# A change to a kernel

A Trainium2 kernel in raw Bass. Each change is traced through the code before it is run; then its result is given, and at the end why.

## The inputs

From the reference program:

~~~python
D_MODEL = 1024
BATCH = 1
SEQ = 256
DEPTH = 1
POOL_WINDOWS = (2, 4, 8, 16)
POOL_WIDTH = D_MODEL // 2
POOL_GROUP = POOL_WIDTH // len(POOL_WINDOWS)
HEAD_DIM = 64
ATTN_GROUPS = ((128, 1), (512, 4), (2048, 16))
HEADS_PER_GROUP = 4
N_HEADS = HEADS_PER_GROUP * len(ATTN_GROUPS)
ATTN_WIDTH = N_HEADS * HEAD_DIM
ATTN_OUT_WIDTH = HEADS_PER_GROUP * HEAD_DIM
ATTN_BLOCK = 128
ROT_DIM = HEAD_DIM // 4
ROPE_THETA = 500000.0
N_BRANCHES = 2
IN_WIDTH = POOL_WIDTH + 3 * ATTN_WIDTH + N_BRANCHES * D_MODEL
N_EXPERTS = 32
TOP_K = 4
D_EXPERT = D_MODEL
SWIGLU_ALPHA = 1.702
SWIGLU_LIMIT = 7.0
MOE_BLOCK = 256
DN_ALPHA = (2.0 * DEPTH) ** 0.25
DN_BETA = (8.0 * DEPTH) ** -0.25
LN_EPS = 1e-5
NEG_INF = -1e30
kernel_name = "hybrid_pool_dilated_attn_moe_deepnorm_adaln"
_drawn_inputs = setup_inputs
def setup_inputs(seed: int = 0) -> dict:
    key = jax.random.key(seed)
    ks = jax.random.split(key, 26)
    nrm = lambda k, shape, s: jax.random.normal(k, shape, jnp.float32) * s
    Dd, L = D_MODEL, DEPTH
    G = len(POOL_WINDOWS)
    x = jax.random.normal(ks[0], (BATCH, SEQ, Dd), jnp.float32)
    c = jax.random.normal(ks[1], (BATCH, Dd), jnp.float32)
    offs = jax.random.randint(ks[2], (BATCH, 1), 0, 4096, jnp.int32)
    positions = (jnp.arange(SEQ, dtype=jnp.int32)[None, :] + offs).astype(jnp.int32)
    return {
        "x": x,
        "c": c,
        "positions": positions,
        "w_ada": nrm(ks[3], (L, Dd, 6 * Dd), 0.1 * Dd ** -0.5),
        "b_ada": nrm(ks[4], (L, 6 * Dd), 0.01),
        "w_in": nrm(ks[5], (L, Dd, IN_WIDTH), Dd ** -0.5),
        "pool_w": nrm(ks[6], (L, G, POOL_GROUP, POOL_GROUP), POOL_GROUP ** -0.5),
        "pool_scale": 1.0 + nrm(ks[7], (L, POOL_WIDTH), 0.1),
        "w_pool_out": nrm(ks[8], (L, POOL_WIDTH, Dd), POOL_WIDTH ** -0.5),
        "w_attn_out": nrm(ks[9], (L, ATTN_OUT_WIDTH, Dd), ATTN_OUT_WIDTH ** -0.5),
        "w_o": nrm(ks[10], (L, Dd, Dd), DN_BETA * Dd ** -0.5),
        "ln1_g": 1.0 + nrm(ks[11], (L, Dd), 0.02),
        "ln1_b": nrm(ks[12], (L, Dd), 0.02),
        "w_router": nrm(ks[13], (L, Dd, N_EXPERTS), Dd ** -0.5),
        "b_router": nrm(ks[14], (L, N_EXPERTS), 0.01),
        "w_gate": nrm(ks[15], (L, N_EXPERTS, Dd, D_EXPERT), Dd ** -0.5),
        "b_gate": nrm(ks[16], (L, N_EXPERTS, D_EXPERT), 0.01),
        "w_up": nrm(ks[17], (L, N_EXPERTS, Dd, D_EXPERT), Dd ** -0.5),
        "b_up": nrm(ks[18], (L, N_EXPERTS, D_EXPERT), 0.01),
        "w_down": nrm(ks[19], (L, N_EXPERTS, D_EXPERT, Dd), DN_BETA * D_EXPERT ** -0.5),
        "b_down": nrm(ks[20], (L, N_EXPERTS, Dd), 0.01),
        "ln2_g": 1.0 + nrm(ks[21], (L, Dd), 0.02),
        "ln2_b": nrm(ks[22], (L, Dd), 0.02),
    }
def setup_inputs(seed=0):
    import zlib
    import numpy as np
    out = dict(_drawn_inputs(seed))
    spreads = {}
    factors = {'b_router': 3.385,
     'b_gate': 22.614,
     'b_up': 33.017,
     'b_down': 8.0,
     'ln2_g': 7.593,
     'ln2_b': 7.795}
    for name, (base, spread) in spreads.items():
        noise = np.random.default_rng([zlib.crc32(name.encode()), seed]).standard_normal(out[name].shape)
        drawn = base * np.exp(spread * noise) if base else spread * noise
        out[name] = __import__('jax').numpy.asarray(drawn.astype(out[name].dtype))
    for name, factor in factors.items():
        out[name] = (out[name] * factor).astype(out[name].dtype)
    return out
~~~

## The kernel

This version passes the check below. Parts that the changes do not touch are left out, as marked.

~~~python
import math
from contextlib import ExitStack
import numpy as np
import concourse.bass as bass
from concourse import mybir
F32 = mybir.dt.float32
BF16 = mybir.dt.bfloat16
I32 = mybir.dt.int32
U32 = mybir.dt.uint32
ALU = mybir.AluOpType
ACT = mybir.ActivationFunctionType
AX = mybir.AxisListType
P = 128
D = 1024
S = 256
NT = S // P
KT = D // P
HALF = 512
# ... lines 19 to 21 left out
HEAD_DIM = 64
GROUPS = ((128, 1), (512, 4), (2048, 16))
NG = len(GROUPS)
HEAD_SLOTS = 4
# ... lines 26 to 29 left out
NE = 32
TOP_K = 4
CAP = 64
# ... lines 33 to 35 left out
DN_ALPHA = 2.0 ** 0.25
# ... lines 37 to 43 left out
BODY = 4
# ... lines 45 to 56 left out
C_IDENT, C_PERM, C_TRI = 0, 128, 256
# ... lines 58 to 99 left out
def layer_kernel(nc, x, c, positions, w_ada, b_ada, w_in, pool_w, pool_scale, w_pool_out, w_attn_out, w_o,
# ... lines 101 to 103 left out
    with ctx:
        def sb(name, shape, dt=F32):
            return ctx.enter_context(nc.sbuf_tensor(name, shape, dt))
        def sem(name):
            return ctx.enter_context(nc.semaphore(name))
        ring = sb("ring", [P, SLOTS * SLOT])
        const = sb("const", [P, N_CONST])
        x_tok = sb("x_tok", [P, NT, D])
        ln_tok = sb("ln_tok", [P, NT * D])
        feat_region = sb("feat_region", [P, KT * S])
        pool_region = sb("pool_region", [P, 2048])
        gate_region = sb("gate_region", [P, 4096])
        attn_region = sb("attn_region", [P, 704])
# ... lines 117 to 123 stand in the diff
            return a if dt is F32 else a.bitcast(dt)
        late = FRONT_SLOTS * SLOT
# ... lines 126 to 136 left out
        xn = ln_tok[:, :].rearrange("p (t n) -> p t n", t=NT)
        u2 = xn
# ... lines 139 to 141 left out
        ln_rows = pool_region[:, :].rearrange("p (r n) -> p r n", r=2)
        gates = gate_region[:, :].rearrange("p (j t) -> p j t", j=2 * KT)
        pool_tmp = gates[:, 12:16, :]
# ... lines 145 to 156 stand in the diff
        row_max, row_sum, row_inv = small[:, 72:74], small[:, 74:76], small[:, 76:78]
        pool_scale_c = small[:, 78:82]
        most_f, most_all = small[:, 82:83], small[:, 83:84]
        most_i = small[:, 84:85].bitcast(I32)
# ... lines 161 to 165 left out
        top_n, top_s, top_r = (view(attn_region, 120 + 2 * k, 2) for k in range(3))
        terms = view(attn_region, 128, NT * TOP_K * NE).rearrange("p (t k e) -> p t k e", t=NT, k=TOP_K)
# ... lines 168 to 174 stand in the diff
        y = view(gate_region, 3072, HALF)
        gate_min = view(gate_region, 3584, HALF)
        x_sel = view(feat_region, 0, HALF).rearrange("p (k r) -> p k r", k=KT)
        h = view(feat_region, 1024, HALF)
# ... lines 179 to 184 left out
        gate2_halves = view(row_region, 512, HALF)
        pick_bias = view(attn_region, 0, 64, BF16, parts=96).rearrange("p (b r) -> p b r", b=2)
        late_rank = view(attn_region, 648, 2).rearrange("p (t r) -> p t r", t=NT)
        scaled_ident = view(acc_region, 0, P)
        y_late = x_tok[:, 0, 0:HALF]
        ident = const[:, C_IDENT:C_IDENT + P]
        ranks = const[:, C_RANKS:C_RANKS + CAP]
        one = const[:, C_ONE:C_ONE + 1]
        eps = const[:, C_EPS:C_EPS + 1]
        bank = [ctx.enter_context(nc.psum_tensor(f"bank{b}", [P, HALF], F32)) for b in range(8)]
        T_BANKS = (4, 0, 1)
        G_BANK, U_BANK, Y_BANK, M_BANK = bank[4], bank[5], bank[6], bank[7]
        def slot(s):
            return ring[:, s * SLOT:(s + 1) * SLOT]
        ADA_BANK, COL_BANK = bank[4], bank[5]
# ... lines 200 to 227 left out
        def expert_source(expert, k):
            rows = expert_rows[k // 2][bass.ds(expert * D + HALF * (k % 2), HALF), :]
            return rows.rearrange("(p k) n -> p k n", k=4)
        def feature_cols(k):
            return slice(HALF * (k // 4) + k % 4, HALF * (k // 4 + 1), 4)
        ld_x, ld_c, ld_const, ld_masks = [sem("ld_x0"), sem("ld_x1")], sem("ld_c"), sem("ld_const"), sem("ld_masks")
        ld_b_ada, ld_pos, ld_pool, ld_bias = sem("ld_b_ada"), sem("ld_pos"), sem("ld_pool"), sem("ld_bias")
        ld_ln1, ld_router, ld_b_down, ld_ln2 = sem("ld_ln1"), sem("ld_router"), sem("ld_b_down"), sem("ld_ln2")
        slot_landed = [sem(f"slot{s}_landed") for s in range(SLOTS)]
        pe_unit_used = sem("pe_unit_used")
        raw_cleared = sem("raw_cleared")
        ada1_landed = [sem(f"ada1_{k}_landed") for k in range(KT)]
# ... lines 240 to 244 left out
        dve_chain = sem("dve_chain")
        std_ready = sem("std_ready")
        moments_ready = sem("moments_ready")
        xn_ready = sem("xn_ready")
        xn_t_done = sem("xn_t_done")
        acc_ready = sem("acc_ready")
# ... lines 251 to 256 stand in the diff
        job_read = sem("job_read")
        angle_ready = sem("angle_ready")
# ... lines 259 to 274 left out
        u2_ready = sem("u2_ready")
# ... lines 276 to 289 left out
        scaled_ready = sem("scaled_ready")
# ... lines 291 to 294 left out
        gate2_ready = sem("gate2_ready")
# ... lines 296 to 300 left out
        gather_done = sem("gather_done")
        scatter_t_done = sem("scatter_t_done")
        x_sel_ready = sem("x_sel_ready")
# ... lines 304 to 318 left out
        ovf_pe, ovf_act, ovf_dve = sem("ovf_pe"), sem("ovf_act"), sem("ovf_dve")
# ... lines 320 to 332 left out
        def _(sp):
# ... lines 334 to 382 left out
            with sp.Fori(1, TURNS) as i:
                for n in range(BODY * UNITS):
                    sp.wait_ge(pe_unit_used, i * (BODY * UNITS) + (n - SLOTS + 1))
# ... lines 386 to 394 left out
            for t in range(NT):
                for hf in range(2):
                    cols = slice(hf * HALF, (hf + 1) * HALF)
                    sp.wait_ge(out_ready, 2 * t + hf + 1)
                    sp.dma_start(out[0, t * P:(t + 1) * P, cols], x_tok[:, t, cols]).then_inc(out_written, 16)
            sp.wait_ge(out_written, 16 * 2 * NT)
        @block.scalar
        def _(act):
# ... lines 403 to 410 left out
            act.dma_start(pos_i, positions.to_broadcast([P, S])).then_inc(ld_pos, 16)
            for t in range(NT):
                act.wait_ge(moments_ready, t + 1)
                nc.scalar.activation(std[:, t:t + 1], moments[:, t, 1:2], ACT.Sqrt, bias=eps).then_inc(std_ready, 1)
            act.wait_ge(ada_cols_ready, 1)
            act.wait_ge(xn_t_done, 1)
            for k in range(KT):
                nc.scalar.activation(u_t[:, k, :], bank[k // 2][:, (k % 2) * S:(k % 2 + 1) * S], ACT.Identity,
                                     bias=shift1[:, k:k + 1], scale=scale1[:, k:k + 1]).then_inc(u_t_ready, 1)
            act.dma_start(masks, mask_table.rearrange("p (g k n) -> p g k n", g=NG, k=2)).then_inc(ld_masks, 16)
            for m in range(3):
                for j, b in enumerate((b_gate, b_up)):
                    act.dma_start(bias_raw[32 * m:32 * m + NE, j, :], b[0]).then_inc(ld_bias, 16)
# ... lines 424 to 437 stand in the diff
                pair = src.rearrange("p (j t) -> p j t", j=2)
                if n < 6:
                    nc.scalar.activation(qk[:, 2 * n:2 * n + 2, :], pair, ACT.Copy).then_inc(job_read, 1)
                elif n < 8:
                    nc.scalar.activation(v_tok[:, n - 6, 0:HALF], src, ACT.Copy).then_inc(job_read, 1)
                elif n == 8:
                    nc.scalar.activation(v_tok[:, :, HALF:ATTN_WIDTH], pair, ACT.Copy).then_inc(job_read, 1)
                elif n < JOB_GATES:
                    j = 2 * (n - 9)
                    nc.scalar.activation(xp_t[:, j:j + 2, :], pair, ACT.Copy).then_inc(job_read, 1)
# ... lines 448 to 454 left out
                else:
                    for j in range(2):
                        g = 2 * (n - JOB_POOL) + j
                        last = nc.scalar.activation(xp_t[:, g, :], pair[:, j, :], ACT.Copy,
                                                    scale=pool_scale_c[:, g:g + 1])
# ... lines 460 to 467 left out
            row(4)
            for n in (7, 8):
                job(n)
# ... lines 471 to 477 stand in the diff
                    part = probs[:, 384 * t:384 * t + 384 * (t + 1)]
                    nc.scalar.activation(part, part, ACT.Exp, bias=row_max[:, t:t + 1],
                                         accum_out=row_sum[:, t:t + 1]).then_inc(exp_ready, 1)
                job(JOB_GATES + 2 * s)
                for g in range(NG):
# ... lines 483 to 490 stand in the diff
              .then_inc(attn_t_ready, 1)
            act.wait_ge(ld_pool, 32)
# ... lines 493 to 495 left out
            act.wait_ge(merged, KT // 2)
            for r, w in enumerate((ln1_g, ln1_b)):
                act.dma_start(ln_rows[:, r, :], w.to_broadcast([P, D])).then_inc(ld_ln1, 16)
# ... lines 499 to 502 left out
            def norm_std(t, k):
                act.wait_ge(moments_ready, 2 + 2 * t + k + 1)
                nc.scalar.activation(std[:, t:t + 1], moments[:, t, 1:2], ACT.Sqrt, bias=eps).then_inc(std_ready, 1)
            def u2_t_half(t, b):
                act.wait_ge(u2_t_done, 2 * t + b + 1)
                nc.scalar.activation(u_t[:, 4 * b:4 * b + 4, t * P:(t + 1) * P],
                                     bank[6 + b][:, :].rearrange("p (k t) -> p k t", k=4),
                                     ACT.Copy).then_inc(u2_t_ready, 1)
            def part(t, m):
# ... lines 512 to 515 left out
                nc.scalar.activation(u2_parts[:, m, t, :], u2[:, t, :], ACT.Copy).then_inc(part_ready, 1)
# ... lines 517 to 522 left out
            norm_std(1, 0)
            act.wait_ge(mix_done, 2 * NT)
# ... lines 525 to 539 stand in the diff
            part(0, 1)
            act.wait_ge(u2_ready, 2 * NT)
# ... lines 542 to 551 left out
            for hf in range(2):
                rows = slice(hf * CAP, hf * CAP + NE)
# ... lines 554 to 562 stand in the diff
                    nc.scalar.activation(scatter_t[:, j % 2], M_BANK[:, 0:S].rearrange("p (t n) -> p t n", t=NT),
# ... lines 564 to 572 stand in the diff
            act.wait_ge(most_ready, 1)
            most = act.value_load(most_i[0:1, :], min_val=0, max_val=S)
            with act.If(most > CAP):
# ... lines 576 to 583 stand in the diff
                        act.wait_ge(ovf_dve, e * (4 * CHUNKS) + (4 * n + 2))
                        nc.scalar.activation(sig, gate_min, ACT.Sigmoid, scale=SWIGLU_ALPHA).then_inc(ovf_act, 1)
                        act.wait_ge(ovf_pe, e * (6 * CHUNKS) + (6 * n + 5))
                        nc.scalar.activation(h_t, G_BANK[:, :].rearrange("p (c n) -> p c n", c=4), ACT.Copy) \
                          .then_inc(ovf_act, 1)
            for t in range(NT):
                act.wait_ge(final_moments, t + 1)
                nc.scalar.activation(std[:, t:t + 1], moments[:, t, 1:2], ACT.Sqrt, bias=eps).then_inc(final_std, 1)
        @block.vector
        def _(dve):
            counts = {}
            def step(ins, s=dve_chain):
                counts[s.name] = counts.get(s.name, 0) + 1
                ins.then_inc(s, 1)
                dve.wait_ge(s, counts[s.name])
# ... lines 599 to 606 left out
            def norm(src, dst, t, n_std):
                for hf in range(2):
                    step(nc.vector.bn_stats(stats[:, t, hf, :], src[:, t, hf * HALF:(hf + 1) * HALF]))
                step(nc.vector.bn_aggr(moments[:, t, :], stats[:, t]), moments_ready)
                dve.wait_ge(std_ready, n_std)
# ... lines 612 to 630 stand in the diff
            def ada(j):
                if j >= 6:
                    dve.wait_ge(acc_read, j - 5)
# ... lines 634 to 636 left out
                for k in range(KT):
                    ins = nc.vector.scalar_tensor_tensor(out=acc, in0=w[:, k, :], scalar=c_silu[:, k:k + 1],
# ... lines 639 to 641 left out
                ins.then_inc(acc_ready, 1)
# ... lines 643 to 647 left out
            for k in range(2):
# ... lines 649 to 652 left out
                src = angle
                for part in TWO_PI_PARTS:
                    step(nc.vector.scalar_tensor_tensor(out=r, in0=turns, scalar=-part, in1=src,
                                                        op0=ALU.mult, op1=ALU.add))
                    src = r
                step(nc.vector.tensor_scalar(r, r, 0.5 * math.pi * k, None, ALU.add))
                step(nc.vector.tensor_scalar(r, r, 3.1415925, -3.1415925, ALU.min, ALU.max), angle_ready)
            dve.wait_ge(ada1_used, KT)
            nc.vector.tensor_copy(ada1_rows, ADA_BANK[:, :]).then_inc(ada1_copied, 1)
            dve.wait_ge(ada1_turned, 1)
            cols = COL_BANK[:, :].rearrange("p (q g r) -> p g q r", q=4, g=4)[:, :, :, 0]
# ... lines 664 to 688 left out
            for s in range(HEAD_SLOTS):
# ... lines 690 to 708 left out
                for t in range(NT):
                    part = probs[:, 384 * t:384 * t + 384 * (t + 1)]
                    dve.wait_ge(exp_ready, 2 * s + t + 1)
# ... lines 712 to 717 stand in the diff
                gp, ga = gates[:, 2 * n:2 * n + 2, :], gates[:, KT + 2 * n:KT + 2 * n + 2, :]
                bp, ba = (bank[b + n % 2][:, :].rearrange("p (j t) -> p j t", j=2) for b in (6, 0))
                step(nc.vector.tensor_tensor(gp, gp, bp, ALU.mult))
                step(nc.vector.tensor_tensor(ga, ga, ba, ALU.mult))
# ... lines 722 to 741 stand in the diff
                step(nc.vector.max(top_v[:, t, :], logits), moe_chain)
                step(nc.vector.tensor_scalar(top_n[:, t:t + 1], top_v[:, t, 0:1], -1.0, None, ALU.mult), top_ready)
# ... lines 744 to 785 left out
            step(scatter_hits(0), moe_chain)
            scatter_weights(0).then_inc(scatter_ready, 1)
# ... lines 788 to 794 stand in the diff
                        ins.then_inc(moe_chain, 1)
                        dve.wait_ge(moe_chain, i * (BODY * own) + (base + j * own + k + 1))
                    dve.wait_ge(gate_done, i * BODY + (j + 1))
                    nc.vector.tensor_scalar(gate_min, G_BANK[:, :], SWIGLU_LIMIT, None, ALU.min) \
                      .then_inc(gate_min_ready, 1)
                    pick_biases(i * BODY + (j + 1), (j + 1) % 2)
                    pick_expert(i * BODY + (j + 2), j % 2).then_inc(picked, 1)
                    dve.wait_ge(scatter_t_done, i * BODY + (j + 1))
                    chain(scatter_hits(i * BODY + (j + 1)), 0)
                    scatter_weights(i * BODY + (j + 1)).then_inc(scatter_ready, 1)
                    dve.wait_ge(sig_ready, i * BODY + (j + 1))
                    chain(nc.vector.tensor_tensor(sig, sig, gate_min, ALU.mult), 1)
                    dve.wait_ge(up_done, i * BODY + (j + 1))
                    chain(nc.vector.tensor_scalar(up_c, U_BANK[:, :], SWIGLU_LIMIT, -SWIGLU_LIMIT,
# ... lines 809 to 814 stand in the diff
            most = dve.value_load(most_i[0:1, :], min_val=0, max_val=S)
            own_ovf = 6
            with dve.If(most > CAP):
                with dve.Fori(0, NE) as e:
                    for n in range(CHUNKS):
                        k = [0]
                        def chain(ins):
                            k[0] += 1
                            ins.then_inc(ovf_chain, 1)
                            dve.wait_ge(ovf_chain, e * (CHUNKS * own_ovf) + (n * own_ovf + k[0]))
# ... lines 825 to 836 left out
                        dve.wait_ge(ovf_act, e * (4 * CHUNKS) + (4 * n + 3))
                        chain(nc.vector.tensor_tensor(sig, sig, gate_min, ALU.mult))
                        nc.vector.scalar_tensor_tensor(out=h, in0=up_c, scalar=1.0, in1=sig,
                                                       op0=ALU.add, op1=ALU.mult).then_inc(ovf_dve, 1)
                        dve.wait_ge(ovf_pe, e * (6 * CHUNKS) + (6 * n + 6))
                        nc.vector.tensor_tensor(y_late, Y_BANK[:, :], gate2_halves, ALU.mult).then_inc(ovf_dve, 1)
# ... lines 843 to 849 left out
            for t in range(NT):
# ... lines 851 to 853 left out
                nc.vector.bn_aggr(moments[:, t, :], stats[:, t]).then_inc(final_moments, 1)
                dve.wait_ge(final_moments, t + 1)
                for hf in range(2):
                    cols = slice(hf * HALF, (hf + 1) * HALF)
# ... lines 858 to 862 left out
                for hf in range(2):
                    cols = slice(hf * HALF, (hf + 1) * HALF)
# ... lines 865 to 868 left out
        def _(pool):
            count = [0]
            def step(ins):
                count[0] += 1
                ins.then_inc(pool_chain, 1)
                pool.wait_ge(pool_chain, count[0])
            nc.gpsimd.memset(ada_bias, 0.0).then_inc(raw_cleared, 1)
            pool.wait_ge(job_read, JOB_GATES)
            src = xp_t
            for k in range(PG):
                dst = (mixed, pool_tmp)[k % 2]
# ... lines 880 to 884 left out
                src = dst
# ... lines 886 to 890 left out
            nc.gpsimd.tensor_tensor(mixed, mixed, xp_t, ALU.subtract).then_inc(pooled, 1)
            pool.wait_ge(merged, KT // 2)
# ... lines 893 to 901 left out
            pool.wait_ge(gate2_ready, 1)
            pool.wait_ge(weight_t_ready, 1)
            nc.gpsimd.tensor_tensor(y, y, gate2_halves, ALU.mult).then_inc(y_ready, 1)
# ... lines 905 to 909 left out
        def _(pe):
# ... lines 911 to 922 left out
            for k in range(KT):
                pe.wait_ge(ada1_landed[k], 16)
                w = unit_view(("ada1", k // 2))[:, k % 2, :]
                for g in range(4):
                    last = nc.tensor.matmul(ADA_BANK[32 * g:32 * g + 32, :], c_silu[:, k:k + 1].to_broadcast([P, 32]),
                                            w[:, g * HALF:(g + 1) * HALF], start=False, stop=k == KT - 1)
                last.then_inc(ada1_used, 1)
            pe.wait_ge(ada1_copied, 1)
# ... lines 931 to 941 stand in the diff
                w, dst = unit_view(u), job_bank(n)
                if n >= 2:
                    pe.wait_ge(job_read, n - 1)
                landed(pe, u)
                if u[1] in (4, 5):
                    for t in ((part,) if u[1] == 4 else range(NT)):
                        cols = slice(0, HALF) if u[1] == 4 else slice(t * S, (t + 1) * S)
# ... lines 949 to 971 left out
            row(4)
            job(7)
            job(8)
# ... lines 975 to 981 stand in the diff
                    for g in range(NG):
                        head = g * HEAD_SLOTS + s
                        rows = slice(HEAD_DIM * (head % 2), HEAD_DIM * (head % 2 + 1))
                        q = qk[rows, head // 2, t * P:(t + 1) * P]
                        keys = qk[rows, QT + head // 2, 0:(t + 1) * P]
                        dst = bank[0][:, g * P:(g + 1) * P] if t == 0 else \
# ... lines 988 to 992 left out
                for g in range(NG):
                    dst = bank[T_BANKS[g]]
# ... lines 995 to 999 left out
                rows = slice(HEAD_DIM * (s % 2), HEAD_DIM * (s % 2 + 1))
                for g in range(NG):
                    pe.wait_ge(probs_t_read, NG * s + g + 1)
                    cols = slice((g * HEAD_SLOTS + s) * HEAD_DIM, (g * HEAD_SLOTS + s + 1) * HEAD_DIM)
                    c0 = (s // 2) * S
                    nc.tensor.matmul(bank[3][rows, c0:c0 + S], v_tok[:, 0, cols], probs_t[:, g, 0:S],
                                     start=g == 0, stop=False)
                    last = nc.tensor.matmul(bank[3][rows, c0 + P:c0 + S], v_tok[:, 1, cols], probs_t[:, g, S:S + P],
                                            start=False, stop=g == NG - 1)
# ... lines 1009 to 1016 stand in the diff
                pe.wait_ge(job_read, JOB_POOL + n - 1)
# ... lines 1018 to 1027 left out
            for n in range(KT // 2):
                if n >= 2:
                    pe.wait_ge(merged, n - 1)
                for w, src, kk, b in ((wp, xp_t, 4, 6), (wa, attn_t, 2, 0)):
                    for q in range(2):
                        f = 2 * n + q
                        for k in range(kk):
                            last = nc.tensor.matmul(bank[b + n % 2][:, q * S:(q + 1) * S],
# ... lines 1036 to 1042 stand in the diff
                        u = ("o", k // 4)
                        if t == 0 and hf == 0 and k % 4 == 0:
# ... lines 1045 to 1047 left out
                        last = nc.tensor.matmul(bank[2 + 2 * t + hf][:, :], gates[:, k, t * P:(t + 1) * P],
                                                unit_view(u)[:, k % 4, hf * HALF:(hf + 1) * HALF],
                                                start=k == 0, stop=k == KT - 1)
                    last.then_inc(mix_done, 1)
            for t in range(NT):
                for k in range(KT):
# ... lines 1054 to 1080 stand in the diff
            pe.wait_ge(tri_ready, 1)
            nc.tensor.matmul(Y_BANK[:, 0:NE], tri_bf, chosen[:, 0, :], start=True, stop=True)
            nc.tensor.matmul(Y_BANK[:, NE:2 * NE], one_bf[:, 0:1].to_broadcast([P, P]), chosen[:, 0, :],
# ... lines 1084 to 1104 left out
            def stream(dst, lhs, tiles, k0, first, last_one):
                for k in range(4):
                    for hf in range(2):
                        last = nc.tensor.matmul(dst[hf * CAP:(hf + 1) * CAP, :], lhs(k0 + k),
                                                tiles[k][:, hf * HALF:(hf + 1) * HALF],
                                                start=first and k == 0, stop=last_one and k == 3)
                return last
# ... lines 1112 to 1125 left out
            def combine(t, b, values, stop, done=None):
                for hf in range(2):
                    rows = slice(hf * CAP, (hf + 1) * CAP)
# ... lines 1129 to 1135 left out
            gather(0).then_inc(gather_done, 1)
            def turn(i, first):
                for j in range(BODY):
                    n0 = UNITS * j
                    b = j % 2
                    def unit_landed(k):
# ... lines 1142 to 1147 left out
                        pe.wait_ge(slot_landed[s], i * (16 * BODY * UNITS // SLOTS) + 16 * (FILLS[s] + m // SLOTS + 1))
                    def tiles(k):
                        n = n0 + k
# ... lines 1151 to 1161 stand in the diff
                    for k in range(2):
                        unit_landed(2 + k)
                        stream(U_BANK, lambda kt: x_sel[:, kt, :], tiles(2 + k), 4 * k, k == 0, False) \
                            .then_inc(pe_unit_used, 1)
                    add_bias(U_BANK, b, 1).then_inc(up_done, 1)
                    pe.wait_ge(scatter_t_ready, i * BODY + (j + 1))
                    pe.wait_ge(picked, i * BODY + (j + 2))
                    gather(1 - b).then_inc(gather_done, 1)
                    pe.wait_ge(h_ready, i * BODY + (j + 1))
                    transpose_hidden().then_inc(h_t_done, 1)
                    pe.wait_ge(y_ready, i * BODY + (j + 1))
                    for t in range(NT):
                        combine(t, 1 - b, y, False)
                    pe.wait_ge(h_t_ready, i * BODY + (j + 1))
                    for k in range(2):
                        unit_landed(4 + k)
                        stream(Y_BANK, hidden_t, tiles(4 + k), 4 * k, k == 0, k == 1) \
                            .then_inc(pe_unit_used, 1)
# ... lines 1180 to 1184 left out
            with pe.If(most > CAP):
                pe.wait_ge(y_ready, NE + 1)
                pe.sem_inc(ovf_pe, 1)
                with pe.Fori(0, NE) as e:
                    pe.wait_ge(ovf_landed, e * (16 * UNITS) + 16 * UNITS)
                    for n in range(CHUNKS):
                        def act_step(k):
                            pe.wait_ge(ovf_act, e * (4 * CHUNKS) + (4 * n + k))
# ... lines 1193 to 1234 left out
~~~

## The check

Each version is built for the chip and then run in the instruction-level simulator with its race detector on. The run must end, and the outputs must be finite and agree with the reference within bounds. A version can fail by a data race, a semaphore race, a deadlock, NaN or inf, wrong values, a read of memory that it has not written, or a refusal by the build. The simulator fills memory that was never written with NaN and refuses most reads of bytes that still belong to an earlier tile.

## Change 1, to the kernel above

~~~diff
--- before.py
+++ after.py
@@ -117,7 +117,7 @@
         acc_region = sb("acc_region", [P, 1024])
         row_region = sb("row_region", [P, 4096])
         bias_parts = sb("bias_parts", [96, 2, D], BF16)
-        router_w = sb("router_w", [P, KT + 1, NE])
+        router_w = sb("router_w", [P, KT + 2, NE])
         small = sb("small", [P, 104])
         def view(t, start, size, dt=F32, parts=P):
             a = t[0:parts, start:start + size]
@@ -145,12 +145,15 @@
         bias_raw = view(gate_region, 0, 2 * D, parts=96).rearrange("p (m n) -> p m n", m=2)
         attn_t = view(attn_region, 0, 2 * S).rearrange("p (j t) -> p j t", j=2)
         ada_acc = acc_region[:, :].rearrange("p (b n) -> p b n", b=2)
-        ada_rows = row_region[:, :].rearrange("p (r n) -> p r n", r=4)
+        gate1_row = view(row_region, 0, D)
+        ada2_rows = view(row_region, D, HALF)
+        shift_terms = view(row_region, D + HALF, KT * NE).rearrange("p (k e) -> p k e", k=KT)
         pool_w_sb = view(row_region, 3584, PG * P).rearrange("p (g d) -> p g d", g=PG)
         ada_bias = view(row_region, 3072, HALF)
         ada1_rows = view(acc_region, 0, HALF)
         c_col, c_silu, c_sig = small[:, 0:8], small[:, 8:16], small[:, 16:24]
         shift1, scale1 = small[:, 24:32], small[:, 32:40]
+        shift2, scale2 = small[:, 86:94], small[:, 94:102]
         stats = small[:, 40:64].rearrange("p (t h s) -> p t h s", t=NT, h=2)
         moments = small[:, 64:68].rearrange("p (t s) -> p t s", t=NT)
         std, rstd = small[:, 68:70], small[:, 70:72]
@@ -168,7 +171,7 @@
         weight = view(attn_region, 384, NT * PADDED).rearrange("p (t e) -> p t e", t=NT)
         rank1 = view(attn_region, 452, NT * PADDED).rearrange("p (t e) -> p t e", t=NT)
         chosen = view(attn_region, 520, 32, BF16).rearrange("p (t e) -> p t e", t=NT)
-        b_router_sb = router_w[0:1, KT, :]
+        b_router_sb, shift_sum = router_w[0:1, KT, :], router_w[:, KT + 1, :]
         tri_bf = view(attn_region, 584, 64, BF16)
         chosen_f = terms[:, :, 0, :]
         u2_parts = view(gate_region, 0, 3072, BF16).rearrange("p (m t n) -> p m t n", m=3, t=NT)
@@ -251,6 +254,9 @@
         acc_read = sem("acc_read")
         parts_ready = sem("parts_ready")
         ada_cols_ready = sem("ada_cols_ready")
+        ada2_copied, ada2_turned = sem("ada2_copied"), sem("ada2_turned")
+        router_scaled = sem("router_scaled")
+        first_x_sel_ready = sem("first_x_sel_ready")
         u_t_ready = sem("u_t_ready")
         row_ready = sem("row_ready")
         job_done = sem("job_done")
@@ -424,14 +430,14 @@
             act.dma_start(pool_w_sb, pool_w[0].rearrange("g c d -> c g d")).then_inc(ld_pool, 16)
             act.dma_start(pool_scale_c, pool_scale[0].rearrange("(g d) -> d g", g=PG),
                           allow_slow_non_contiguous=True).then_inc(ld_pool, 16)
-            act.dma_start(router_w[:, 0:KT, :], w_router[0].rearrange("(k p) e -> p k e", p=P)) \
+            act.dma_start(router_w[:, 0:KT, :].rearrange("p (c q) e -> p c q e", c=2),
+                          w_router[0].rearrange("(c p q) e -> p c q e", c=2, q=4)) \
                .then_inc(ld_router, 16)
             act.dma_start(b_router_sb, b_router).then_inc(ld_router, 16)
-            def row(j, src=bank[5]):
+            def row(j):
                 act.wait_ge(acc_read, j - 3)
-                r = j - 4
-                nc.scalar.activation(ada_rows[:, r // 2, (r % 2) * HALF:(r % 2 + 1) * HALF], src[:, :],
-                                     ACT.Copy, bias=0.0 if r // 2 == 1 else 1.0).then_inc(row_ready, 1)
+                nc.scalar.activation(gate1_row[:, (j - 4) * HALF:(j - 3) * HALF], bank[5][:, :],
+                                     ACT.Copy, bias=1.0).then_inc(row_ready, 1)
             def job(n):
                 act.wait_ge(job_done, n + 1)
                 src = job_bank(n)[:, :]
@@ -471,7 +477,6 @@
             row(5)
             for n in (9, 10):
                 job(n)
-            row(6)
             for s in range(HEAD_SLOTS):
                 for t in range(NT):
                     act.wait_ge(scores_read, 2 * s + t + 1)
@@ -483,8 +488,9 @@
                     act.wait_ge(probs_t_done, NG * s + g + 1)
                     nc.scalar.activation(probs_t[:, g, :], bank[T_BANKS[g]][:, 0:384], ACT.Copy) \
                       .then_inc(probs_t_read, 1)
-                if s >= 1:
-                    row(6 + s)
+                if s == HEAD_SLOTS - 1:
+                    act.wait_ge(acc_read, 6)
+                    nc.scalar.activation(ada2_rows, bank[5][:, :], ACT.Copy).then_inc(ada2_copied, 1)
                 job(JOB_GATES + 2 * s + 1)
             act.wait_ge(attn_done, 1)
             nc.scalar.activation(attn_t, bank[3][:, :].rearrange("p (j t) -> p j t", j=2), ACT.Copy) \
@@ -525,15 +531,9 @@
             for b in range(2):
                 u2_t_half(0, b)
             part(0, 0)
+            nc.scalar.activation(scaled_ident, ident, ACT.Copy, scale=DN_ALPHA).then_inc(scaled_ready, 1)
             act.wait_ge(acc_read, 8)
-            row(10, bank[2])
-            row(11, bank[3])
-            nc.scalar.activation(scaled_ident, ident, ACT.Copy, scale=DN_ALPHA).then_inc(scaled_ready, 1)
-            act.wait_ge(row_ready, 8)
-            for hf in range(2):
-                last = nc.scalar.activation(gate2_halves[hf * CAP:(hf + 1) * CAP, :],
-                                            ada_rows[hf * CAP:(hf + 1) * CAP, 3, hf * HALF:(hf + 1) * HALF], ACT.Copy)
-            last.then_inc(gate2_ready, 1)
+            nc.scalar.activation(gate2_halves, bank[2][:, :], ACT.Copy, bias=1.0).then_inc(gate2_ready, 1)
             norm_std(1, 1)
             nc.scalar.activation(tri_bf, const[:, C_TRI:C_TRI + P], ACT.Copy).then_inc(tri_ready, 1)
             nc.scalar.activation(small[:, 102:103], eps, ACT.Exp)
@@ -554,9 +554,12 @@
                 last = nc.scalar.activation(scatter_t[rows, 1],
                                             U_BANK[rows, 0:S].rearrange("p (t n) -> p t n", t=NT), ACT.Copy)
             last.then_inc(weight_t_ready, 1)
+            def select_tile(k):
+                return nc.scalar.activation(x_sel[:, k, :], M_BANK[:, k * CAP:(k + 1) * CAP], ACT.Identity,
+                                            bias=shift2[:, k:k + 1], scale=scale2[:, k:k + 1])
             act.wait_ge(gather_done, 1)
-            nc.scalar.activation(x_sel, M_BANK[:, :].rearrange("p (k r) -> p k r", k=KT), ACT.Copy) \
-              .then_inc(x_sel_ready, 1)
+            for k in range(KT):
+                select_tile(k).then_inc(first_x_sel_ready, 1)
             with act.Fori(0, TURNS) as i:
                 for j in range(BODY):
                     act.wait_ge(scatter_t_done, i * BODY + (j + 1))
@@ -564,9 +567,6 @@
                                          ACT.Copy).then_inc(scatter_t_ready, 1)
                     act.wait_ge(gate_min_ready, i * BODY + (j + 1))
                     nc.scalar.activation(sig, gate_min, ACT.Sigmoid, scale=SWIGLU_ALPHA).then_inc(sig_ready, 1)
-                    act.wait_ge(gather_done, i * BODY + (j + 2))
-                    nc.scalar.activation(x_sel, M_BANK[:, :].rearrange("p (k r) -> p k r", k=KT),
-                                         ACT.Copy).then_inc(x_sel_ready, 1)
                     act.wait_ge(h_t_done, i * BODY + (j + 1))
                     nc.scalar.activation(h_t, G_BANK[:, :].rearrange("p (c n) -> p c n", c=4), ACT.Copy) \
                       .then_inc(h_t_ready, 1)
@@ -576,8 +576,9 @@
                 with act.Fori(0, NE) as e:
                     for n in range(CHUNKS):
                         act.wait_ge(ovf_pe, e * (6 * CHUNKS) + (6 * n + 2))
-                        nc.scalar.activation(x_sel, M_BANK[:, :].rearrange("p (k r) -> p k r", k=KT),
-                                             ACT.Copy).then_inc(ovf_act, 1)
+                        for k in range(KT):
+                            last = select_tile(k)
+                        last.then_inc(ovf_act, 1)
                         act.wait_ge(ovf_pe, e * (6 * CHUNKS) + (6 * n + 3))
                         nc.scalar.activation(scatter_t[:, 0], M_BANK[:, 0:S].rearrange("p (t n) -> p t n", t=NT),
                                              ACT.Copy).then_inc(ovf_act, 1)
@@ -612,19 +613,26 @@
                 step(nc.vector.reciprocal(rstd[:, t:t + 1], std[:, t:t + 1]))
                 return nc.vector.tensor_scalar(dst[:, t, :], src[:, t, :], moments[:, t, 0:1], rstd[:, t:t + 1],
                                                ALU.subtract, ALU.mult)
-            def scaled_norm(src, dst, t, n_std, scale_row, shift_row, s=dve_chain):
+            def scaled_norm(t, n_std):
                 step(nc.vector.bn_aggr(moments[:, t, :], stats[:, t]), moments_ready)
-                step(nc.vector.scalar_tensor_tensor(out=dst[:, t, :], in0=src[:, t, :], scalar=moments[:, t, 0:1],
-                                                    in1=scale_row, op0=ALU.subtract, op1=ALU.mult))
+                step(nc.vector.scalar_tensor_tensor(out=x_tok[:, t, :], in0=x_tok[:, t, :], scalar=moments[:, t, 0:1],
+                                                    in1=ln_rows[:, 0, :], op0=ALU.subtract, op1=ALU.mult))
                 dve.wait_ge(std_ready, n_std)
                 step(nc.vector.reciprocal(rstd[:, t:t + 1], std[:, t:t + 1]))
                 for hf in range(2):
                     cols = slice(hf * HALF, (hf + 1) * HALF)
-                    step(nc.vector.scalar_tensor_tensor(out=dst[:, t, cols], in0=dst[:, t, cols],
-                                                        scalar=rstd[:, t:t + 1], in1=shift_row[:, cols],
-                                                        op0=ALU.mult, op1=ALU.add), s)
-                    if s is dve_chain:
-                        step(nc.vector.bn_stats(stats[:, t, hf, :], dst[:, t, cols]))
+                    step(nc.vector.scalar_tensor_tensor(out=x_tok[:, t, cols], in0=x_tok[:, t, cols],
+                                                        scalar=rstd[:, t:t + 1], in1=ln_rows[:, 1, cols],
+                                                        op0=ALU.mult, op1=ALU.add))
+                    step(nc.vector.bn_stats(stats[:, t, hf, :], x_tok[:, t, cols]))
+            def plain_norm(t, n_std):
+                step(nc.vector.bn_aggr(moments[:, t, :], stats[:, t]), moments_ready)
+                dve.wait_ge(std_ready, n_std)
+                step(nc.vector.reciprocal(rstd[:, t:t + 1], std[:, t:t + 1]))
+                for hf in range(2):
+                    cols = slice(hf * HALF, (hf + 1) * HALF)
+                    step(nc.vector.tensor_scalar(u2[:, t, cols], x_tok[:, t, cols], moments[:, t, 0:1],
+                                                 rstd[:, t:t + 1], ALU.subtract, ALU.mult), u2_ready)
             for t in range(NT):
                 dve.wait_ge(ld_x[t], 16)
                 norm(x_tok, xn, t, t + 1).then_inc(xn_ready, 1)
@@ -712,6 +720,17 @@
                     step(nc.vector.reciprocal(row_inv[:, t:t + 1], row_sum[:, t:t + 1]))
                     step(nc.vector.tensor_scalar(part, part, row_inv[:, t:t + 1], None, ALU.mult), probs_ready)
                 ada(8 + s)
+            dve.wait_ge(ld_router, 32)
+            dve.wait_ge(ada2_turned, 1)
+            cols = bank[5][:, :].rearrange("p (q g r) -> p g q r", q=4, g=4)[:, :, :, 0]
+            step(nc.vector.tensor_copy(shift2.rearrange("p (g q) -> p g q", g=2), cols[:, 0:2]))
+            step(nc.vector.tensor_scalar(scale2.rearrange("p (g q) -> p g q", g=2), cols[:, 2:4], 1.0, None, ALU.add))
+            step(nc.vector.tensor_tensor(shift_terms, router_w[:, 0:KT, :],
+                                         shift2.unsqueeze(2).to_broadcast([P, KT, NE]), ALU.mult))
+            step(nc.vector.tensor_reduce(shift_sum, shift_terms.rearrange("p k e -> p e k"), AX.X, ALU.add))
+            step(nc.vector.tensor_tensor(shift_sum[0:1, :], shift_sum[0:1, :], b_router_sb, ALU.add))
+            step(nc.vector.tensor_tensor(router_w[:, 0:KT, :], router_w[:, 0:KT, :],
+                                         scale2.unsqueeze(2).to_broadcast([P, KT, NE]), ALU.mult), router_scaled)
             for n in range(KT // 2):
                 dve.wait_ge(job_read, JOB_POOL + 2)
                 dve.wait_ge(branch_done, n + 1)
@@ -722,20 +741,20 @@
                 step(nc.vector.tensor_tensor(gp, gp, ga, ALU.add), merged)
             step(nc.vector.memset(weight[:, :, NE:PADDED], 0.0), moe_chain)
             step(nc.vector.memset(rank1[:, :, NE:PADDED], 0.0), moe_chain)
-            dve.wait_ge(row_ready, 6)
+            dve.wait_ge(row_ready, 2)
             for t in range(NT):
                 for hf in range(2):
                     cols = slice(hf * HALF, (hf + 1) * HALF)
                     dve.wait_ge(mix_done, 2 * t + hf + 1)
-                    step(nc.vector.tensor_tensor(xn[:, t, cols], bank[2 + 2 * t + hf][:, :], ada_rows[:, 0, cols],
+                    step(nc.vector.tensor_tensor(xn[:, t, cols], bank[2 + 2 * t + hf][:, :], gate1_row[:, cols],
                                                  ALU.mult))
                     step(nc.vector.scalar_tensor_tensor(out=x_tok[:, t, cols], in0=x_tok[:, t, cols],
                                                         scalar=DN_ALPHA, in1=xn[:, t, cols],
                                                         op0=ALU.mult, op1=ALU.add))
                     step(nc.vector.bn_stats(stats[:, t, hf, :], x_tok[:, t, cols]))
                 dve.wait_ge(ld_ln1, 32)
-                scaled_norm(x_tok, x_tok, t, 2 + 2 * t + 1, ln_rows[:, 0, :], ln_rows[:, 1, :])
-                scaled_norm(x_tok, u2, t, 2 + 2 * t + 2, ada_rows[:, 2, :], ada_rows[:, 1, :], u2_ready)
+                scaled_norm(t, 2 + 2 * t + 1)
+                plain_norm(t, 2 + 2 * t + 2)
             for t in range(NT):
                 dve.wait_ge(logits_done, t + 1)
                 logits = bank[4 + t][:, 0:NE]
@@ -788,7 +807,7 @@
             step(nc.vector.tensor_reduce(most_f, rank1[:, :, 0:NE], AX.XY, ALU.max), most_f_ready)
             dve.wait_ge(gate2_ready, 1)
             base = counts[moe_chain.name]
-            own = 3
+            own = 4
             with dve.Fori(0, TURNS) as i:
                 for j in range(BODY):
                     def chain(ins, k):
@@ -809,6 +828,11 @@
                                                   ALU.min, ALU.max), 2)
                     nc.vector.scalar_tensor_tensor(out=h, in0=up_c, scalar=1.0, in1=sig,
                                                    op0=ALU.add, op1=ALU.mult).then_inc(h_ready, 1)
+                    dve.wait_ge(gather_done, i * BODY + (j + 2))
+                    chain(nc.vector.tensor_tensor(x_sel, M_BANK[:, :].rearrange("p (k r) -> p k r", k=KT),
+                                                  scale2.unsqueeze(2).to_broadcast([P, KT, CAP]), ALU.mult), 3)
+                    nc.vector.tensor_tensor(x_sel, x_sel, shift2.unsqueeze(2).to_broadcast([P, KT, CAP]), ALU.add) \
+                      .then_inc(x_sel_ready, 1)
                     dve.wait_ge(pe_unit_used, i * (BODY * UNITS) + UNITS * (j + 1))
                     nc.vector.tensor_tensor(y, Y_BANK[:, :], gate2_halves, ALU.mult).then_inc(y_ready, 1)
             dve.wait_ge(most_ready, 1)
@@ -931,11 +955,18 @@
             for q in range(4):
                 last = nc.tensor.transpose(COL_BANK[:, q * P:(q + 1) * P], ada1_rows[:, q * P:(q + 1) * P], ident)
             last.then_inc(ada1_turned, 1)
-            def row(j, dst=bank[5]):
+            def row(j):
                 pe.wait_ge(acc_ready, j - 3)
-                if 4 < j < 10:
-                    pe.wait_ge(row_ready, j - 4)
-                nc.tensor.matmul(dst[:, :], one.to_broadcast([P, P]), ada_acc[:, j % 2, :],
+                if j == 5:
+                    pe.wait_ge(row_ready, 1)
+                nc.tensor.matmul(bank[5][:, :], one.to_broadcast([P, P]), ada_acc[:, j % 2, :],
+                                 start=True, stop=True).then_inc(acc_read, 1)
+            def row_group(j):
+                pe.wait_ge(acc_ready, j - 3)
+                if j == 6:
+                    pe.wait_ge(row_ready, 2)
+                rows = slice(32 * (j - 6), 32 * (j - 5))
+                nc.tensor.matmul(bank[5][rows, :], one.to_broadcast([P, 32]), ada_acc[:, j % 2, :],
                                  start=True, stop=True).then_inc(acc_read, 1)
             def job(n):
                 u, part = jobs[n]
@@ -975,7 +1006,7 @@
             row(5)
             job(9)
             job(10)
-            row(6)
+            row_group(6)
             pe.wait_ge(rotated, QT)
             for s in range(HEAD_SLOTS):
                 for t in range(NT):
@@ -1009,8 +1040,12 @@
                 if s == HEAD_SLOTS - 1:
                     last.then_inc(attn_done, 1)
                 if s >= 1:
-                    row(6 + s)
+                    row_group(6 + s)
                 job(JOB_GATES + 2 * s + 1)
+            pe.wait_ge(ada2_copied, 1)
+            for q in range(4):
+                last = nc.tensor.transpose(bank[5][:, q * P:(q + 1) * P], ada2_rows[:, q:HALF:4], ident)
+            last.then_inc(ada2_turned, 1)
             pe.wait_ge(ld_pool, 32)
             pe.wait_ge(pooled, 1)
             for n in range(2):
@@ -1036,7 +1071,7 @@
                                                     w[:, k, f * P:(f + 1) * P], src[:, k, :],
                                                     start=k == 0, stop=k == kk - 1)
                 last.then_inc(branch_done, 1)
-            pe.wait_ge(row_ready, 6)
+            pe.wait_ge(router_scaled, 1)
             for t in range(NT):
                 for hf in range(2):
                     for k in range(KT):
@@ -1054,27 +1089,29 @@
                     if k % 4 == 0:
                         pe.wait_ge(u2_ready, 2 * t + k // 4 + 1)
                     last = nc.tensor.transpose(bank[6 + k // 4][:, (k % 4) * P:(k % 4 + 1) * P],
-                                               u2[:, t, k * P:(k + 1) * P], ident)
+                                               u2[:, t, feature_cols(k)], ident)
                     if k % 4 == 3:
                         last.then_inc(u2_t_done, 1)
                 if t == 0:
                     pe.wait_ge(moments_ready, 3)
-                    row(10, bank[2])
-                    row(11, bank[3])
-                    pe.wait_ge(ld_router, 32)
+                    for hf in range(2):
+                        pe.wait_ge(acc_ready, 7 + hf)
+                        last = nc.tensor.matmul(bank[2][hf * CAP:(hf + 1) * CAP, :], one.to_broadcast([P, CAP]),
+                                                ada_acc[:, hf, :], start=True, stop=True)
+                        last.then_inc(acc_read, 1)
                 for k in range(KT):
                     if k % 4 == 0:
                         pe.wait_ge(u2_t_ready, 2 * t + k // 4 + 1)
                     nc.tensor.matmul(bank[4 + t][:, 0:NE], u_t[:, k, t * P:(t + 1) * P], router_w[:, k, :],
                                      start=k == 0, stop=False)
-                nc.tensor.matmul(bank[4 + t][:, 0:NE], one[0:1, :].to_broadcast([1, P]), b_router_sb,
+                nc.tensor.matmul(bank[4 + t][:, 0:NE], one.to_broadcast([P, P]), shift_sum,
                                  start=False, stop=True).then_inc(logits_done, 1)
                 for n in ((0, 1, 2), (3,))[t]:
                     if n == 0:
                         pe.wait_ge(scaled_ready, 1)
                     if n == 2:
                         pe.wait_ge(moments_ready, 2 + 2 * NT)
-                        pe.wait_ge(row_ready, 8)
+                        pe.wait_ge(gate2_ready, 1)
                     nc.tensor.matmul(bank[n][:, :], scaled_ident, x_tok[:, n // 2, (n % 2) * HALF:(n % 2 + 1) * HALF],
                                      start=True, stop=False).then_inc(seeded, 1)
             pe.wait_ge(weight_ready, 1)
@@ -1151,11 +1188,15 @@
                         if first and SLOTS <= n < SLOTS + EXTRA:
                             return extra_tiles[n - SLOTS]
                         return ring_tiles(n if first and n < SLOTS else n - EXTRA)
-                    pe.wait_ge(x_sel_ready, i * BODY + (j + 1))
+                    def gathered(kt):
+                        if first and j == 0:
+                            pe.wait_ge(first_x_sel_ready, kt + 1)
+                        return x_sel[:, kt, :]
+                    if not first or j > 0:
+                        pe.wait_ge(x_sel_ready, i * BODY + j)
                     for k in range(2):
                         unit_landed(k)
-                        stream(G_BANK, lambda kt: x_sel[:, kt, :], tiles(k), 4 * k, k == 0, False) \
-                            .then_inc(pe_unit_used, 1)
+                        stream(G_BANK, gathered, tiles(k), 4 * k, k == 0, False).then_inc(pe_unit_used, 1)
                     add_bias(G_BANK, b, 0).then_inc(gate_done, 1)
                     pe.wait_ge(scatter_ready, i * BODY + (j + 1))
                     transpose_scatter().then_inc(scatter_t_done, 1)
~~~

### Trace

1. Hunks in order.
 - `router_w` grows to KT+2 slabs (+128 B per partition). `ada_rows` becomes `gate1_row` (row_region 0:1024), `ada2_rows` (1024:1536) and `shift_terms` (1536:1792); `shift2`/`scale2` take small 86:102. `shift_sum` is added.
 - New semaphores: `ada2_copied`, `ada2_turned`, `router_scaled`, `first_x_sel_ready`.
 - ACT: router DMA layout, `row` for gate1 only, a bank 5 copy at s=3, `scaled_ident` moved, `gate2_halves` taken from bank 2, per-tile x_sel, loop x_sel removed.
 - DVE: `plain_norm`, router scaling, `row_ready` 6 becomes 2, `own` 3 becomes 4, x_sel built in the loop.
 - PE: `row_group`, four transposes, `feature_cols` transposes, gate2 matmuls in halves of bank 2, bias matmul, new x_sel waits.

2. Do the groups hold the right vectors? j = 4,5 is gate1, 6,7 shift2, 8,9 scale2, 10,11 gate2, as the old biases on `r // 2` show. `row_group` puts j=6..9 in partitions 0:32, 32:64, 64:96, 96:128 of bank 5, so all 128×512 words are written. Transpose q gives out[p, r] = row r at feature 4p+q. With `"p (q g r) -> p g q r"` and r=0, `cols[p, g, q]` is half g, feature 4p+q. Thus shift2 column k=4g+q is feature 512g+4p+q, exactly `feature_cols(k)` = slice(512*(k//4)+k%4, ..., 4). The router DMA `"(c p q) e -> p c q e"` and the u2 transposes use the same order. Layout agrees.

3. Can bank 5 be overwritten too early? `row_group(6)` waits `row_ready` 2, after ACT has read row 5. ACT waits `acc_read` 6, which is row_group(9): counts are row4=1, row5=2, groups 6..9 = 3..6. PE then waits `ada2_copied` before the transposes, and DVE waits `ada2_turned`. The logits later use bank 5 after `router_scaled`. Lines 988-992 are hidden, so other users of bank 5 cannot be checked. On the printed lines, ordered.

4. Is there a cycle around `ada`? ada(10) at s=2 waits `acc_read` 5, which is row_group(8) at s=2 and needs ada(8), made at s=0. ada(11) waits 6, which needs ada(9), made at s=1. ACT's `acc_read` 6 at s=3 precedes only job(JOB_GATES+7), issued by PE after row_group(9). No cycle.

5. Is the router algebra the same? Logits are (n·scale2 + shift2)·W + b. `shift_terms` uses `router_w` before the in-place scaling; `step` waits on each instruction. `shift_sum` holds per-partition sums with the bias added on partition 0, and `one.to_broadcast([P, P])` sums them over the partitions. Same value, and `ld_router` 32 covers both DMAs.

6. x_sel in the loop. Iteration n waits `x_sel_ready` n; DVE produces n+1 during it, after `gather_done` n+2, which PE issues after both the gate and up streams of iteration n. Iteration 0 uses `first_x_sel_ready` 1..8 from ACT. Middle trip i=3, j=1: wait 13, and thirteen increments come from iterations 0..12. Chain values: k=0..3 with `own` 4, no repeats. M_BANK is next written by `transpose_scatter`, after that iteration's `x_sel_ready` wait. The last trip has `gather_done` 33. The overflow path begins at `y_ready` NE+1, after the final DVE x_sel write. Closed. The DVE operands are one PSUM input plus SBUF, which the Trainium skill allows.

7. Does `gate2_halves` (row_region 512:1024) destroy `gate1_row` early? The last gate1 read is at t=1, followed by the fifth `moments_ready`. ACT's `norm_std(1, 0)` waits 2+2+0+1 = 5 earlier in its queue. Closed. Bank 2 gets two 64-row halves after `moments_ready` 3, past the DVE reads of mix t=0; ACT reads it after `acc_read` 8; the seed for n=2 waits `gate2_ready`.

8. The moved line: `nc.scalar.activation(scaled_ident, ident, ACT.Copy, scale=DN_ALPHA)` now stands before `act.wait_ge(acc_read, 8)`. Its destination is `view(acc_region, 0, P)`. `ada_acc` is acc_region as `(b n)`, b=2, so buffer 0 is columns 0:512. Does anyone still read columns 0:128? PE's new gate2 matmul for hf=0 reads `ada_acc[:, 0, :]`, all 512 columns, which hold ada row 10. Formerly ACT waited `acc_read` 8 first, which covered that read.

9. Does another wait cover it? ACT before the write has `norm_std(1, 0)` (moments_ready 5, from DVE), `mix_done` 4 (PE, before the u2 transposes), and `u2_t_half(0, b)` with `u2_t_done` 1 and 2. PE increments `u2_t_done` to 2 with the last t=0 transpose, and only afterwards runs `pe.wait_ge(moments_ready, 3)`, `pe.wait_ge(acc_ready, 7 + hf)` and the matmul. The DVE events ACT has seen do not depend on `acc_read` 7 either: ada(11) waits only for 6. `part(0, 0)` has hidden lines 512-515; the printed part increments `part_ready` only. So ACT's write and PE's read of acc_region 0:128 both follow `u2_t_done` 2, with nothing between them.

10. Would timing protect it? ACT first does two PSUM copies and one [128, 1024] copy, so PE probably reads first and the values may be right. That is no ordering: the Trainium skill's overview says engines run in parallel and synchronise only through semaphores. `scaled_ready` orders only the later seeds, not this earlier read.

11. Weighing: layouts, counts, the router algebra and the loop handshakes close. The write of `scaled_ident` over ada buffer 0 is unordered with PE's gate2 matmul on every schedule that the printed waits allow. The forecast is a race report on acc_region, unless hidden lines of `part` order it.

Verdict before the run: it fails with a data race (chance of passing: 8 in 100).

### Result

The version failed with a data race.

~~~text
RaceCondition: Single-core race (core 0)
WRITE(acc_region) without proper synchronization with prior op READ(acc_region) which is PE instruction #537, but this WRITE is only synchronized with PE instructions through #536.
Prior Instruction I-2389 :  PE Matmult wait:S[acc_ready]>=7 out=[dt.float32@bank2_set:[[512, 64], [1, 512]]] in=[dt.float32@acc_region_set:[[1024, 128], [1, 512]], dt.float32@const_set+580:[[581, 128], [0, 64]]] start_tensor_calc=True stop_tensor_calc=True tile_size=(128, 64) tile_position=(0, 0)  update:S[acc_read]++1
Current Instruction I-525 : ACT Activation out=[dt.float32@acc_region_set:[[1024, 128], [1, 128]]] in=[dt.float32@const_set:[[581, 128], [1, 128]], 0, 1.189207115002721, 0] func=ActivationFunctionType.Copy  update:S[scaled_ready]++1
  F
~~~

## Trying a fix

Step 9 found this fault. The reader, PE instruction #537, is the `hf` = 0 gate2 matmul: it waits `acc_ready` 7, writes `bank2` and raises `acc_read`. The writer is the `scaled_ident` activation, synchronized only through #536. The repair must put that write after `acc_read` 8, already waited on the next line.

~~~diff
--- before.py
+++ after.py
@@ -532,6 +532,6 @@
                 u2_t_half(0, b)
             part(0, 0)
+            act.wait_ge(acc_read, 8)
             nc.scalar.activation(scaled_ident, ident, ACT.Copy, scale=DN_ALPHA).then_inc(scaled_ready, 1)
-            act.wait_ge(acc_read, 8)
             nc.scalar.activation(gate2_halves, bank[2][:, :], ACT.Copy, bias=1.0).then_inc(gate2_ready, 1)
             norm_std(1, 1)
~~~

`acc_read` reaches 8 only after both gate2 matmuls have read `ada_acc`, so the write over columns 0:128 follows the reads. No count changes. PE waits for `scaled_ready` only after it issues those matmuls and the first logits, so no cycle forms. The remaining risk is a second race in the new `x_sel` handshake or a hidden user of bank 5 or `row_region`; the printed waits close those, so a pass is likely. Chance of passing: 84 in 100.

The patched version passed the check.

The run confirms that the move ends the reported race and that no other fault shows in the check; the patched version was not run on a chip. The patch cures the fault. It gives up the early `scaled_ident` write; a wait for `acc_read` 7 before that write would also do, since the `hf` = 1 matmul reads only columns 512:1024. The forecast's "the printed waits close those" is false for a hidden user of bank 5 or of `row_region`: printed waits cannot settle what left-out lines do, and step 3 had left bank 5 open.

## Why change 1 failed

The rule is that a write over bytes that another engine reads must be ordered after the last of those reads, by a wait that counts that read or something ordered after it. It comes from the message and from the overview page of the Trainium skill. Before the change, the wait for `acc_read` 8 stood ahead of the write.

A chip has the same exposure. If ACT won, the identity times `DN_ALPHA` would make gate2 wrong in up to 128 columns (not run).

The trace in hindsight. The forecast before the first run was right. Steps 8 and 9 decided it.

Step 4 is false in "precedes only job(JOB_GATES+7)": on ACT's queue that wait also stands before `act.wait_ge(attn_done, 1)` and all later work. Its finding of no cycle holds, since `acc_read` 6 comes from row_group(9), whose own wait is only for ada(9) from s=1, and the printed PE work just ahead of it at s=3 waits for `probs_t_read`, which ACT raises before its `acc_read` wait.

Step 3 left bank 5 partly open over left-out lines; the patched version's pass shows no fault there. Steps 9 and 11 left the hidden lines of `part` open, and the race report settles that `part` gives no protecting wait. Step 10's guess that PE "probably reads first" was not tested on a chip.

To carry over. When an instruction moves ahead of a wait in the same queue, look up which other views share its destination's bytes, and check that the waits still ahead of it order it after the last reads and writes of those bytes on other engines, directly or through a chain of waits.
